# A change to a kernel

A Trainium2 kernel in raw Bass. Each change is traced through the code before it is run; then its result is given, and at the end why.

## The inputs

From the reference program:

~~~python
D_MODEL = 1024
BATCH = 1
SEQ = 128
DEPTH = 1
DEC_BATCH = 1
DEC_SEQ = 512
PAST_LEN = 128
GRID_W = 64
HEAD_DIM = 64
N_HEADS = 12
N_KV_HEADS = 4
GQA_GROUP = N_HEADS // N_KV_HEADS
ATTN_DIM = N_HEADS * HEAD_DIM
KV_DIM = N_KV_HEADS * HEAD_DIM
F_GROUPS = 4
F_HD = 64
F_DIM = F_GROUPS * F_HD
MIX_DIM = F_DIM + ATTN_DIM
IN_DIM = F_DIM + ATTN_DIM + 2 * KV_DIM
WINDOW = 128
Q_BLOCK = 128
ROPE_THETA = 10000.0
N_EXPERTS = 64
TOP_K = 8
N_EXPERT_GROUPS = 8
TOPK_GROUPS = 4
EXPERT_DIM = 256
SHARED_DIM = 256
ROUTED_SCALE = 2.5
MOE_BLOCK = 128
EPS = 1e-6
kernel_name = 'hybrid_fourier_swa_moe_diffusion_step'
_drawn_inputs = setup_inputs
def setup_inputs(seed: int = 0) -> dict:
    key = jax.random.key(seed)
    ks = jax.random.split(key, 24)
    f32 = jnp.float32
    def nrm(k, shape, scale):
        return jax.random.normal(k, shape, f32) * scale
    D = D_MODEL
    return {
        'x_prompt': nrm(ks[0], (BATCH, SEQ, D), 1.0),
        'x_sample': nrm(ks[1], (DEC_BATCH, DEC_SEQ, D), 1.0),
        'cache_k': nrm(ks[2], (DEC_BATCH, DEPTH, PAST_LEN, N_KV_HEADS, HEAD_DIM), 1.0),
        'cache_v': nrm(ks[3], (DEC_BATCH, DEPTH, PAST_LEN, N_KV_HEADS, HEAD_DIM), 1.0),
        'c': nrm(ks[4], (DEC_BATCH, D), 1.0),
        'c_ctx': nrm(ks[5], (D,), 1.0),
        'w_mod': nrm(ks[6], (DEPTH, D, 6 * D), 0.5 * D ** -0.5),
        'b_mod': nrm(ks[7], (DEPTH, 6 * D), 0.02),
        'norm1': 1.0 + nrm(ks[8], (DEPTH, D), 0.05),
        'w_in': nrm(ks[9], (DEPTH, D, IN_DIM), D ** -0.5),
        'w_fourier': nrm(ks[10], (DEPTH, F_GROUPS, F_HD, F_HD), F_HD ** -0.5),
        'sink': nrm(ks[11], (DEPTH, N_HEADS), 0.5),
        'w_out': nrm(ks[12], (DEPTH, MIX_DIM, D), MIX_DIM ** -0.5),
        'norm2': 1.0 + nrm(ks[13], (DEPTH, D), 0.05),
        'w_router': nrm(ks[14], (DEPTH, D, N_EXPERTS), D ** -0.5),
        'router_bias': nrm(ks[15], (DEPTH, N_EXPERTS), 0.01),
        'w_gate': nrm(ks[16], (DEPTH, N_EXPERTS, D, EXPERT_DIM), D ** -0.5),
        'w_up': nrm(ks[17], (DEPTH, N_EXPERTS, D, EXPERT_DIM), D ** -0.5),
        'w_down': nrm(ks[18], (DEPTH, N_EXPERTS, EXPERT_DIM, D), EXPERT_DIM ** -0.5),
        'ws_gate': nrm(ks[19], (DEPTH, D, SHARED_DIM), D ** -0.5),
        'ws_up': nrm(ks[20], (DEPTH, D, SHARED_DIM), D ** -0.5),
        'ws_down': nrm(ks[21], (DEPTH, SHARED_DIM, D), SHARED_DIM ** -0.5),
        'norm_f': 1.0 + nrm(ks[22], (D,), 0.05),
    }
def setup_inputs(seed=0):
    import zlib
    import numpy as np
    out = dict(_drawn_inputs(seed))
    spreads = {}
    factors = {'sink': 8.0}
    for name, (base, spread) in spreads.items():
        noise = np.random.default_rng([zlib.crc32(name.encode()), seed]).standard_normal(out[name].shape)
        drawn = base * np.exp(spread * noise) if base else spread * noise
        out[name] = __import__('jax').numpy.asarray(drawn.astype(out[name].dtype))
    for name, factor in factors.items():
        out[name] = (out[name] * factor).astype(out[name].dtype)
    return out
~~~

## The kernel

This version passes the check below. Parts that the changes do not touch are left out, as marked.

~~~python
from contextlib import ExitStack
import numpy as np
import concourse.bass as bass
from concourse import mybir
F32 = mybir.dt.float32
BF16 = mybir.dt.bfloat16
I32 = mybir.dt.int32
U32 = mybir.dt.uint32
ALU = mybir.AluOpType
ACT = mybir.ActivationFunctionType
AX = mybir.AxisListType.X
P = 128
D = 1024
KD = D // P
LAT = 4
T = 1 + LAT
NTOK = T * P
# ... lines 18 to 22 left out
E = 64
# ... lines 24 to 29 left out
R = 32
# ... lines 31 to 47 left out
TILES = tuple((n, u) for n, r in enumerate(ORDER) for u in range(UNITS[r]))
NQ = len(TILES) // 4
LAST = tuple((FIRST[n] + UNITS[r] - 1) // 4 for n, r in enumerate(ORDER))
XGROUPS = 14
XBLK = 4 * XGROUPS
NT = NQ + XBLK
SLOTS = 5
RBUF = 12
# ... lines 56 to 65 stand in the diff
    keep = np.zeros((P, C_N), np.float32)
    keep[:, C_ID:C_ID + P] = np.eye(P)
# ... lines 68 to 75 left out
    keep[:, C_COL] = a
    keep[:E, C_COL + 1] = key
# ... lines 78 to 83 stand in the diff
            tiles[ORDER[TILES[4 * b + j][0]], j, b] = 1.0
# ... lines 85 to 114 left out
def build(nc, x_prompt, x_sample, cache_k, cache_v, c, c_ctx, w_mod, b_mod, norm1, w_in, w_fourier, sink,
# ... lines 116 to 118 left out
    with ctx:
        def sb(name, shape, dt=F32):
# ... lines 121 to 127 stand in the diff
        xs = sb("xs", [P, T, D])
        reg_h = sb("reg_h", [P, 5120])
        reg_p = sb("reg_p", [P, 7680])
        reg_b = sb("reg_b", [P, 6144])
        reg_y = sb("reg_y", [P, 2560])
        def view(reg, off, *dims):
            n = int(np.prod(dims))
            v = reg[:, off:off + n]
            if len(dims) == 2:
                v = v.rearrange("p (a b) -> p a b", a=dims[0])
            if len(dims) == 3:
                v = v.rearrange("p (a b c) -> p a b c", a=dims[0], b=dims[1])
            return v
# ... lines 141 to 170 left out
        m_cs = view(reg_b, 4864, 2, 2, P)
        g1bc = view(ring, slot(0) + 4096, 2, D)
# ... lines 173 to 178 stand in the diff
        def halves(reg, off, n):
# ... lines 180 to 185 left out
        h2row = view(reg_y, 0, 2, D)
        b_oh = [halves(reg, off, 2 * TOPK * NT).rearrange("p (k v b) -> p k v b", k=TOPK, v=2)
                for reg, off in ((reg_h, 4224), (reg_y, 0))]
# ... lines 189 to 195 stand in the diff
        gm = view(reg_p, 6656, T, E)
        gate_s = view(reg_p, 6976, NQ + 1)
        gate_x = reg_p[:, 6976 + NQ:6976 + NQ + 1]
# ... lines 199 to 205 stand in the diff
        h_t = view(reg_y, 2048, 2, 2 * P)
        keep = sb("keep", [P, C_N])
        ident, ones, iota = keep[:, C_ID:C_ID + P], keep[:, C_ONE:C_ONE + P], keep[:, C_IOTA:C_IOTA + P]
# ... lines 209 to 248 left out
        ecol = view(reg_b, 3904, NT)
        pick = view(reg_b, 4224, 2, E)
# ... lines 251 to 266 left out
        shift = view(reg_b, 4832, E)
# ... lines 268 to 275 stand in the diff
        s_x = sem("tokens_in")
# ... lines 277 to 296 left out
        s_a2 = sem("a2_steps")
# ... lines 298 to 337 left out
        s_x2 = sem("outproj_read")
# ... lines 339 to 345 stand in the diff
        s_r = sem("logits_done")
        s_re = sem("logit_exp_ready")
        s_gm = sem("gates_ready")
        s_gmo = sem("gates_out")
        s_mm = sem("expert_mask_ready")
        s_rt = sem("routing_products_done")
# ... lines 352 to 362 left out
        s_tab = sem("tables_ready")
# ... lines 364 to 368 left out
        s_she = sem("shared_h_t_ready")
        s_shd = sem("shared_down_done")
        s_shm = sem("shared_gated")
        s_shx = sem("shared_added")
# ... lines 373 to 381 stand in the diff
        s_ht = sem("block_h_transposed")
        s_he = sem("block_h_t_ready")
        s_y = sem("block_down_done")
        s_ya = sem("block_y_by_act")
        s_yb = sem("block_y_by_dve")
        s_yo = [sem(f"scattered{i}") for i in range(2)]
        s_gc = sem("block_gates_ready")
        s_rowl = sem("last_token_row_in")
        s_du = sem("second_rows_summed_by_dve")
        s_zero = sem("zero_rows_out")
        s_kept = sem("kept_block_tokens_ready")
        s_epe = sem("extra_block_steps_by_pe")
        s_eact = sem("extra_block_steps_by_act")
        s_edve = sem("extra_block_steps_by_dve")
# ... lines 396 to 413 left out
        homes = (view(ring, slot(3), SLOT), view(ring, slot(0), SLOT), view(ring, slot(1), SLOT), view(reg_p, 0, SLOT),
                 view(ring, slot(2), SLOT))
# ... lines 416 to 419 left out
        def at_least(eng, s, value):
            if not isinstance(value, int) or value > 0:
                eng.wait_ge(s, value)
        def w_gu(home):
            return home[:, 0:4096].rearrange("p (w k f) -> p k w f", w=2, k=KD)
        def w_dn(home):
            return home[:, 4096:SLOT].rearrange("p (k n) -> p k n", k=2)
        n_even, n_odd = (NQ + 1) // 2, NQ // 2
# ... lines 428 to 452 left out
        KEPT = NQ - 2
        def scattered(b):
# ... lines 455 to 462 stand in the diff
        wmod_v = w_mod[0].rearrange("(p k) n -> p k n", p=P)
# ... lines 464 to 467 left out
        def _(sp):
# ... lines 469 to 524 left out
            def load_down(n, e):
                sp.dma_start(homes[n % SLOTS][:, 4096:SLOT], rows_of(wd_v, e)).then_inc(s_dn[n % SLOTS], 16)
# ... lines 527 to 529 left out
            sp.dma_start(ring[:, o + 4096:o + SLOT], ws_down[0].rearrange("(p k) n -> p (k n)", p=P)).then_inc(s_ring[SHARED], 16)
# ... lines 531 to 536 stand in the diff
# ... lines 537 to 542 left out
# ... lines 543 to 549 stand in the diff
                sp.wait_ge(s_g, LAST[n - SLOTS] + 1)
                load_gate_up(n, e[n])
            def next_down(n):
                sp.wait_ge(s_y, LAST[n - SLOTS] + 1)
# ... lines 554 to 565 left out
            groups = sp.value_load(trip[0:1, 0:1], min_val=0, max_val=XGROUPS)
            with sp.If(groups > 0):
                with sp.Fori(0, XGROUPS) as i:
                    with sp.If(i < groups):
# ... lines 570 to 576 stand in the diff
            sp.wait_ge(s_y, KEPT)
            sp.wait_ge(s_yo[0], 16 * (n_even - 1))
            sp.wait_ge(s_yo[1], groups * 64 + 16 * (n_odd - 1))
            sp.wait_ge(s_zero, 32)
# ... lines 581 to 599 left out
        def _(pool):
# ... lines 601 to 622 left out
            for cond in range(2):
                pool.tensor_tensor(a2bc[:, cond, :], a2bc[:, cond, :], n2bc, ALU.mult).then_inc(s_a2, 1)
# ... lines 625 to 717 stand in the diff
# ... lines 718 to 721 left out
            act.dma_start(keep[:], keep_c).then_inc(s_small, 16)
# ... lines 723 to 857 left out
            def shared_silu(t):
# ... lines 859 to 863 left out
                act.copy(up[:, t % 2, :], bank[2 + t % 2][:, F:2 * F])
# ... lines 865 to 875 stand in the diff
                act.copy(h2t[:, t, 0:4, :], bank[4][:, :].rearrange("p (a b) -> p a b", a=4)).then_inc(s_t2a, 1)
            logit_exp(T - 1)
            act.dma_start(nfbc, norm_f.rearrange("(a n) -> a n", a=1).to_broadcast([P, D])).then_inc(s_nf, 16)
            def shared_h_t(t):
                act.wait_ge(s_sht, t + 1)
                if t >= 2:
                    act.wait_ge(s_shd, t - 1)
                act.copy(h_t[:, t % 2, :], bank[4][:, 0:2 * P]).then_inc(s_she, 1)
# ... lines 884 to 890 stand in the diff
# ... lines 891 to 906 left out
# ... lines 907 to 928 stand in the diff
                act.activation(sg[:, p, :], bank[2 + p][:, 0:F], ACT.Silu).then_inc(s_sg, 1)
# ... lines 930 to 952 stand in the diff
            groups = act.value_load(trip[0:1, 0:1], min_val=0, max_val=XGROUPS)
            with act.If(groups > 0):
# ... lines 955 to 974 stand in the diff
            for t in range(T):
                act.wait_ge(s_x3, t + 1)
                act.activation(squared, xs[:, t, :], ACT.Square,
                               accum_out=ssq[:, 2 * T + t:2 * T + t + 1]).then_inc(s_ssq, 1)
# ... lines 979 to 982 left out
        def _(dve):
# ... lines 984 to 1183 left out
            for t in range(T):
# ... lines 1185 to 1205 left out
                if t == T - 1:
                    dve.wait_ge(s_h2a, T)
                    dve.tensor_tensor(h2row[:, t % 2, :], h2row[:, t % 2, :], sh2bc[:, cond, :], ALU.add).then_inc(s_h2, 1)
# ... lines 1209 to 1212 left out
            route(T - 2)
# ... lines 1214 to 1220 stand in the diff
# ... lines 1221 to 1224 left out
            dve.wait_ge(s_rt, 2)
# ... lines 1226 to 1229 left out
            link(dve.scalar_tensor_tensor(by_rank[0:E, 2, :], rank, scal[0:E, 0:1], iota[0:E, 0:E], ALU.is_equal, ALU.mult))
            dve.tensor_reduce(rank_e, by_rank[0:E, 2, :], AX, ALU.add).then_inc(s_ecol, 1)
# ... lines 1232 to 1237 stand in the diff
            link(dve.tensor_scalar(xb[:], over_i[:], 0.0, None, ALU.max))
            link(dve.tensor_tensor_scan(xinc[:], ones[:, 0:E], xb[:], float(NQ), ALU.mult, ALU.add))
# ... lines 1240 to 1249 left out
            link(dve.tensor_scalar(code_i, code.rearrange(flat), -BIG, None, ALU.add))
            link(dve.tensor_single_scalar(part_i, code_i, P - 1, ALU.bitwise_and))
# ... lines 1252 to 1259 stand in the diff
                    dve.wait_ge(s_tb, t - 1)
                    dve.wait_ge(s_oh, t - 1)
                    dve.wait_ge(s_ohr, t - 1)
                with nc.allow_low_precision("zeros, ones and tokens under 128 are exact"):
                    dve.tensor_tensor(hit, iota[:, 0:NT].unsqueeze(1).to_broadcast([P, TOPK, NT]),
                                      block_f[:, t, :].unsqueeze(2).to_broadcast([P, TOPK, NT]), ALU.is_equal).then_inc(s_hit, 1)
                    dve.wait_ge(s_hit, t + 1)
                    dve.tensor_scalar(blocks[:, :, 1, :], hit, scal[:, 0:1], None, ALU.mult)
                    dve.tensor_tensor(place, iota.unsqueeze(1).to_broadcast([P, TOPK, P]),
                                      place_f[:, t, :].unsqueeze(2).to_broadcast([P, TOPK, P]), ALU.is_equal).then_inc(s_oh, 1)
            link(dve.tensor_scalar(x_cmp, xinc, scal[:, 4:5], None, ALU.is_le))
            dve.tensor_reduce(x_e, x_cmp, AX, ALU.add).then_inc(s_ecol, 1)
            dve.wait_ge(s_tb, T)
            link(dve.tensor_copy(row_p, bank[6][:, NT:2 * NT]))
# ... lines 1274 to 1280 stand in the diff
            dve.tensor_copy(trip[:], tripn[:])
            dve.wait_ge(s_rt, 5)
# ... lines 1283 to 1288 stand in the diff
                dve.wait_ge(s_shd, t + 1)
                at_least(dve, s_shx, t)
                for hf in range(2):
                    cols = slice(512 * hf, 512 * hf + 512)
                    last = dve.tensor_tensor(sh_tmp[:, cols], bank[SHARED_BANKS[t][hf]][:, :], g2bc[:, min(t, 1), cols], ALU.mult)
# ... lines 1294 to 1306 stand in the diff
                dve.wait_ge(s_gc, cb + 1)
# ... lines 1308 to 1316 stand in the diff
            def gated(b, p):
                dve.wait_ge(s_sg, b + 1)
                at_least(dve, s_ht, b - 1)
                dve.tensor_tensor(hh[:, p, :], sg[:, p, :], bank[2 + p][:, F:2 * F], ALU.mult).then_inc(s_h, 1)
            def y_out(b):
                y_half(b, b % 2, scattered(b), gate_s[:, b:b + 1], y_banks(b)[1])
            def kept_tokens():
# ... lines 1324 to 1329 left out
                for i in range(2):
                    for t in range(T):
# ... lines 1332 to 1355 stand in the diff
            with dve.If(groups > 0):
                with dve.Fori(0, XGROUPS) as i:
# ... lines 1358 to 1372 stand in the diff
            dve.wait_ge(s_nf, 16)
# ... lines 1374 to 1379 left out
            def first_rows(t):
                rows = token_rows(4 * t)
# ... lines 1382 to 1436 left out
        def _(pe):
# ... lines 1438 to 1713 left out
            def gate_up(home, out, x_of, ks=range(KD)):
                w = w_gu(home)
                for k in ks:
                    last = pe.matmul(bank[out][:, :], x_of(k), w[:, k], start=(k == 0), stop=(k == KD - 1))
                return last
            def h_transposes(src):
                v = src.rearrange("p (q j) -> p j q", j=2)
                for j in range(2):
                    last = pe.transpose(bank[4][:, j * P:(j + 1) * P], v[:, j, :], ident)
                return last
# ... lines 1724 to 1730 left out
            def shared_h_t(t):
                pe.wait_ge(s_shh, t + 1)
                at_least(pe, s_she, t)
                h_transposes(sg_up[t]).then_inc(s_sht, 1)
            def shared_down(t):
# ... lines 1736 to 1744 stand in the diff
# ... lines 1745 to 1812 left out
# ... lines 1813 to 1845 stand in the diff
                p = b % 2
                tiles = [n for n, u in TILES[4 * b:4 * b + 4]]
# ... lines 1848 to 1856 stand in the diff
                for hf in range(2):
                    for i in range(2):
                        for j, n in enumerate(tiles):
# ... lines 1860 to 1936 stand in the diff
            pe.wait_ge(s_yb, KEPT + 1)
# ... lines 1938 to 1977 left out
~~~

## The check

Each version is built for the chip and then run in the instruction-level simulator with its race detector on. The run must end, and the outputs must be finite and agree with the reference within bounds. A version can fail by a data race, a semaphore race, a deadlock, NaN or inf, wrong values, a read of memory that it has not written, or a refusal by the build. The simulator fills memory that was never written with NaN and refuses most reads of bytes that still belong to an earlier tile. The race detector takes semaphore waits and drains, with what follows from them, as order. Queue order serves between TensorE's matmuls and transposes, except in the row-tile case below; on another engine it does not order a compute instruction's write after an earlier compute instruction's read, whatever the distance. It also counts as data races, when nothing orders them, two engines on one PSUM bank and 32-partition quadrant, reads included; two matmuls from different row tiles of one tiling mode into one bank and quadrant; and two Pool instructions in which different Q7 cores both read or both write the same 16 partitions, the cores being counted from each operand's start partition. A wait on an engine's compute instruction covers its earlier compute instructions. Most reads of SBUF or PSUM bytes last written under another tensor's name are refused, padding included.

## Change 1, to the kernel above

~~~diff
--- before.py
+++ after.py
@@ -56,10 +56,9 @@
 NROW = NTOK * TOPK
 SLOT = 6144
 LATER = 2 * KD
-ROW = D + E
 BIG = 65536.0
 HIT = 1e30
-C_ID, C_ONE, C_IOTA, C_VT, C_KEY, C_PERM, C_COL, C_N = 0, 128, 256, 384, 392, 456, 520, 525
+C_ID, C_ONE, C_IOTA, C_VT, C_KEY, C_PERM, C_COL, C_N = 0, 128, 256, 384, 392, 456, 520, 526
 D_ROPE, D_DFT, D_C64, D_S64, D_U, D_ML, D_MR, D_N = 0, 512, 768, 896, 1024, 1152, 1280, 1408
 def shape_constants():
     a = np.arange(P)
@@ -78,6 +77,7 @@
     keep[list(ORDER), C_COL + 2] = R * np.array(FIRST)
     keep[list(ORDER), C_COL + 3] = -R * (np.array(FIRST) + np.array([UNITS[r] for r in ORDER]))
     keep[:, C_COL + 4] = a + NQ
+    keep[:, C_COL + 5] = a // R
     tiles = np.zeros((E, 4, NQ), np.float32)
     for b in range(NQ):
         for j in range(4):
@@ -121,7 +121,9 @@
             return ctx.enter_context(nc.sbuf_tensor(name, shape, dt))
         def sem(name):
             return ctx.enter_context(nc.semaphore(name))
-        h2_dram = nc.dram_tensor("h2_rows", (NTOK, ROW), F32, kind="Internal").ap()
+        h2_dram = nc.dram_tensor("h2_rows", (NTOK, D), F32, kind="Internal").ap()
+        h2_quarters = h2_dram.rearrange("t (g q) -> (t g) q", g=4)
+        gates_dram = nc.dram_tensor("gate_rows", (NTOK, E), F32, kind="Internal").ap()
         y_dram = nc.dram_tensor("expert_rows", (NROW, D), F32, kind="Internal").ap()
         mod_dram = nc.dram_tensor("mod_rows", (6, 2, D), F32, kind="Internal").ap()
         ring = sb("ring", [P, 4 * SLOT])
@@ -173,6 +175,7 @@
         a2bc = view(ring, slot(1) + 4096, 2, D)
         sh2bc = view(reg_b, 2048, 2, D)
         n2bc = view(reg_b, 4096, D)
+        h2perm = view(reg_b, 4096, D)
         g2bc = view(reg_b, 0, 2, D)
         nfbc = view(reg_b, 2048, D)
         h2t = view(reg_p, 0, T, KD * P).rearrange("p t (k q) -> p t k q", k=KD)
@@ -189,7 +192,8 @@
         hits = [halves(reg, off, TOPK * NT).rearrange("p (k b) -> p k b", k=TOPK) for reg, off in ((reg_h, 3200), (reg_y, 1024))]
         row_p = view(reg_h, 3712, NT)
         tile_i = view(reg_h, 3840, NT).bitcast(U32)
-        xg = view(reg_h, 0, 2, ROW)
+        xq = view(reg_h, 0, 2, D)
+        xgate = view(reg_h, 2 * D, 2, E)
         xg_t = view(reg_h, 2176, 2, KD * P)
         hh = view(reg_h, 4224, 2, F)
         sg = view(reg_p, 6144, 2, F)
@@ -199,7 +203,8 @@
         yb = view(reg_y, 0, 2, D)
         token_hit = (view(reg_b, 5120, T, P), view(reg_b, 3072, T, P))
         token_at = view(reg_b, 4944, 2, T)
-        xt_x = xg[:, 0, 0:D]
+        xt_x = xq[:, 0, :]
+        quarter_at = view(reg_p, 7168, 4, NT).bitcast(U32)
         zeros = view(reg_b, 5120, D)
         gated_sum = view(reg_h, 0, D)
         squared = view(reg_h, D, D)
@@ -268,8 +273,9 @@
         x_cmp = view(reg_b, 4608, E)
         row_i = sb("row_i", [P, NT], U32)
         tok_i = sb("tok_i", [P, NT], U32)
-        tokc = sb("tokc", [P, 2], U32)
-        rowc = sb("rowc", [P, 2], U32)
+        tok_f = sb("tok_f", [P, NT])
+        tokc = sb("tokc", [P, 5], U32)
+        rowc = sb("rowc", [P, 1], U32)
         bank = [ctx.enter_context(nc.psum_tensor(f"bank{i}", [P, 512], F32)) for i in range(8)]
         s_c = sem("conditions_in")
         s_small = sem("small_inputs_in")
@@ -339,7 +345,8 @@
         s_x2r = sem("x2_ready")
         s_h2a = sem("h2_rows_scaled")
         s_h2 = sem("h2_rows_ready")
-        s_h2o = [sem(f"h2_rows_out{i}") for i in range(2)]
+        s_h2p = sem("h2_rows_in_quarters")
+        s_h2o = sem("h2_rows_out")
         s_t2 = sem("h2_transposed")
         s_t2a = sem("h2t_by_act")
         s_t2b = sem("h2t_by_dve")
@@ -373,9 +380,9 @@
         s_xg = [sem(f"gathered{i}") for i in range(2)]
         s_idx = sem("pool_index_copied")
         s_pool = sem("pool_wait_passed")
-        s_xt = sem("block_transposed")
-        s_xa = sem("block_t_by_act")
-        s_xb = sem("block_t_by_dve")
+        s_tokf = sem("row_tokens_ready")
+        s_rep = sem("row_tokens_spread")
+        s_xb = sem("block_rows_transposed")
         s_g = sem("block_gate_up_done")
         s_sg = sem("block_silu_ready")
         s_h = sem("block_h_ready")
@@ -455,8 +462,6 @@
             return 16 * (b // 2)
         def y_banks(b):
             return (0, 1) if b == KEPT else (5, 6)
-        def xt_banks(b):
-            return (5, 6) if b >= 2 and b % 2 == 0 and b < KEPT else (0, 1)
         wg_v = w_gate.rearrange("l e (p k) f -> (l e) p (k f)", p=P)
         wu_v = w_up.rearrange("l e (p k) f -> (l e) p (k f)", p=P)
         wd_v = w_down.rearrange("l e (p k) n -> (l e) p (k n)", p=P)
@@ -531,6 +536,9 @@
             sp.wait_ge(s_mta, 2 * T)
             for cond in range(2):
                 broadcast(g2bc[:, cond, :], mod_dram[5, cond:cond + 1, :], s_g2)
+            for t in range(T):
+                sp.wait_ge(s_h2p, t + 1)
+                sp.dma_start(h2_dram[t * P:(t + 1) * P, :], h2perm).then_inc(s_h2o, 16)
             sp.wait_ge(s_op, 2 * T)
             sp.wait_ge(s_x2, 2 * T)
             sp.wait_ge(s_h2a, T)
@@ -543,7 +551,7 @@
             load_gate_up(3, e[3])
             sp.wait_ge(s_shg, T)
             load_down(3, e[3])
-            sp.wait_ge(s_xg[0], 16)
+            sp.wait_ge(s_xg[0], 80)
             load_gate_up(4, e[4])
             def next_gate_up(n):
                 e[n] = sp.value_load(eid[0:1, n:n + 1], min_val=0, max_val=E - 1)
@@ -570,7 +578,7 @@
                         for j in range(4):
                             x = sp.value_load(eid[0:1, bass.ds(i * 4 + E + j, 1)], min_val=0, max_val=E - 1)
                             sp.wait_ge(s_y, KEPT)
-                            sp.wait_ge(s_epe, i * 16 + 4 * j + 1)
+                            sp.wait_ge(s_epe, i * 12 + 3 * j + 1)
                             sp.dma_start(homes[4][:, 0:2048], rows_of(wg_v, x)).then_inc(s_xw, 16)
                             sp.dma_start(homes[4][:, 2048:4096], rows_of(wu_v, x)).then_inc(s_xw, 16)
                             sp.dma_start(homes[4][:, 4096:SLOT], rows_of(wd_v, x)).then_inc(s_xw, 16)
@@ -625,93 +633,88 @@
             for cond in range(2):
                 pool.wait_ge(s_a2, cond + 1)
                 pool.tensor_tensor(a2bc[:, cond, :], a2bc[:, cond, :], n2bc, ALU.add).then_inc(s_a2, 1)
+            pool.wait_ge(s_a2, 4)
+            def quarters_first(t):
+                pool.wait_ge(s_h2, t + 1)
+                at_least(pool, s_h2o, 16 * t)
+                pool.tensor_copy(h2perm.rearrange("p (g k i) -> p g k i", g=4, k=KD),
+                                 h2row[:, t % 2, :].rearrange("p (g i k) -> p g k i", g=4, k=KD)).then_inc(s_h2p, 1)
             for t in range(T - 1):
                 pool.wait_ge(s_x2, 2 * t + 2)
                 pool.tensor_tensor(xs[:, t, :], xs[:, t, :], x2_tmp, ALU.add).then_inc(s_x2r, 1)
                 pool.wait_ge(s_h2a, t + 1)
                 pool.tensor_tensor(h2row[:, t % 2, :], h2row[:, t % 2, :], sh2bc[:, min(t, 1), :], ALU.add)\
                     .then_inc(s_h2, 1)
+                quarters_first(t)
+            quarters_first(T - 1)
             for t in range(T):
                 pool.wait_ge(s_shs, t + 1)
                 pool.tensor_tensor(sg_up[t], sg_up[t], up[:, t % 2, :], ALU.mult).then_inc(s_shh, 1)
-            pool.wait_ge(s_tab, 1)
-            for b in range(2):
-                pool.tensor_copy(tokc[:, b:b + 1], tok_i[:, b:b + 1]).then_inc(s_idx, 1)
-            pool.wait_ge(s_h2o[0], 48)
-            pool.wait_ge(s_h2o[1], 32)
+            pool.wait_ge(s_tab, 2)
+            pool.wait_ge(s_h2o, 16 * T)
             pool.wait_ge(s_gmo, 16)
-            def gather(p):
-                pool.indirect_dma_start(out=xg[:, p, :], out_offset=None, in_=h2_dram,
-                                        in_offset=bass.IndirectOffsetOnAxis(ap=tokc[:, p:p + 1], axis=0),
+            def gather(p, quarters, tokens):
+                for j in range(4):
+                    pool.indirect_dma_start(out=xq[:, p, 2 * P * j:2 * P * (j + 1)], out_offset=None, in_=h2_quarters,
+                                            in_offset=bass.IndirectOffsetOnAxis(ap=quarters(j), axis=0),
+                                            bounds_check=4 * NTOK - 1, oob_is_err=False).then_inc(s_xg[p], 16)
+                pool.indirect_dma_start(out=xgate[:, p, :], out_offset=None, in_=gates_dram,
+                                        in_offset=bass.IndirectOffsetOnAxis(ap=tokens, axis=0),
                                         bounds_check=NTOK - 1, oob_is_err=False).then_inc(s_xg[p], 16)
-            def scatter(cb, p, copied, earlier, by_act=None, by_dve=None):
-                at_least(pool, s_yo[p], earlier)
-                pool.sem_inc(s_pool, 1)
-                pool.tensor_copy(rowc[:, p:p + 1], row_i[:, bass.ds(cb, 1)]).then_inc(s_idx, 1)
-                pool.wait_ge(*(by_act or (s_ya, cb + 1)))
-                pool.wait_ge(*(by_dve or (s_yb, cb + 1)))
-                pool.wait_ge(s_idx, copied)
-                pool.sem_inc(s_pool, 1)
-                pool.indirect_dma_start(out=y_dram, out_offset=bass.IndirectOffsetOnAxis(ap=rowc[:, p:p + 1], axis=0),
+            def next_gather(b):
+                if b < NQ:
+                    if b >= 2:
+                        pool.wait_ge(s_xb, b - 1)
+                        pool.wait_ge(s_gc, b - 1)
+                    gather(b % 2, lambda j: quarter_at[:, j, b:b + 1], tok_i[:, b:b + 1])
+            def scatter(p, rows):
+                pool.indirect_dma_start(out=y_dram, out_offset=bass.IndirectOffsetOnAxis(ap=rows, axis=0),
                                         in_=yb[:, p, :], in_offset=None,
                                         bounds_check=NROW - 1, oob_is_err=False).then_inc(s_yo[p], 16)
-            COPIES = 2 * NQ + 1
-            pool.wait_ge(s_idx, 2)
-            gather(0)
-            gather(1)
-            copies = [2]
-            def next_gather(b):
-                if b < NQ:
-                    pool.wait_ge(s_xt, b - 1)
-                    pool.wait_ge(s_gc, b - 1)
-                    pool.tensor_copy(tokc[:, b % 2:b % 2 + 1], tok_i[:, b:b + 1]).then_inc(s_idx, 1)
-                    copies[0] += 1
-                    pool.wait_ge(s_idx, copies[0])
-                    gather(b % 2)
             def next_scatter(b):
-                copies[0] += 1
-                scatter(b, b % 2, copies[0], scattered(b))
-            next_gather(2)
-            next_gather(3)
+                pool.wait_ge(s_ya, b + 1)
+                pool.wait_ge(s_yb, b + 1)
+                scatter(b % 2, row_i[:, b:b + 1])
+            for b in range(3):
+                next_gather(b)
             pool.wait_ge(s_sht, T)
             pool.memset(zeros, 0.0).then_inc(s_idx, 1)
+            pool.wait_ge(s_idx, 1)
             for b in (KEPT, KEPT + 1):
-                pool.tensor_copy(rowc[:, b % 2:b % 2 + 1], row_i[:, b:b + 1]).then_inc(s_idx, 1)
-            copies[0] += 3
-            pool.wait_ge(s_idx, copies[0])
-            for p in range(2):
-                pool.indirect_dma_start(out=y_dram, out_offset=bass.IndirectOffsetOnAxis(ap=rowc[:, p:p + 1], axis=0),
+                pool.indirect_dma_start(out=y_dram, out_offset=bass.IndirectOffsetOnAxis(ap=row_i[:, b:b + 1], axis=0),
                                         in_=zeros, in_offset=None,
                                         bounds_check=NROW - 1, oob_is_err=False).then_inc(s_zero, 16)
-            for b in range(0, NQ, 2):
-                if b == 2:
-                    pool.wait_ge(s_zero, 32)
-                if b:
-                    next_scatter(b - 2)
-                    if b - 1 < KEPT:
-                        next_scatter(b - 1)
+            next_gather(3)
+            pool.wait_ge(s_zero, 32)
+            for b in range(KEPT):
                 next_gather(b + 4)
-                next_gather(b + 5)
+                next_scatter(b)
             pool.wait_ge(s_trip, 1)
             groups = pool.value_load(trip[0:1, 0:1], min_val=0, max_val=XGROUPS)
             with pool.If(groups > 0):
                 with pool.Fori(0, XGROUPS) as i:
                     with pool.If(i < groups):
                         for j in range(4):
-                            b, done = i * 4 + NQ + j, i * 8 + COPIES + 2 * j
-                            pool.wait_ge(s_xt, KEPT + 1)
-                            pool.wait_ge(s_gc, KEPT + 1)
-                            pool.wait_ge(s_epe, i * 16 + 4 * j + 1)
+                            b, done = i * 4 + NQ + j, i * 12 + 1 + 3 * j
+                            pool.wait_ge(s_xb, NQ)
+                            pool.wait_ge(s_gc, NQ)
+                            pool.wait_ge(s_epe, i * 12 + 3 * j + 1)
                             pool.wait_ge(s_edve, i * 16 + 4 * j + 1)
+                            pool.wait_ge(s_yo[1], i * 64 + 16 * (n_odd - 1 + j))
                             pool.sem_inc(s_pool, 1)
-                            pool.tensor_copy(tokc[:, 1:2], tok_i[:, bass.ds(b, 1)]).then_inc(s_idx, 1)
-                            pool.wait_ge(s_idx, done + 1)
+                            pool.tensor_copy(tokc[:, 0:4], quarter_at[:, :, bass.ds(b, 1)].rearrange("p j b -> p (j b)"))\
+                                .then_inc(s_idx, 1)
+                            pool.tensor_copy(tokc[:, 4:5], tok_i[:, bass.ds(b, 1)]).then_inc(s_idx, 1)
+                            pool.tensor_copy(rowc[:], row_i[:, bass.ds(b, 1)]).then_inc(s_idx, 1)
+                            pool.wait_ge(s_idx, done + 3)
                             pool.sem_inc(s_pool, 1)
-                            gather(1)
-                            scatter(b, 1, done + 2, i * 64 + 16 * (n_odd - 1 + j),
-                                    (s_eact, i * 16 + 4 * j + 5), (s_edve, i * 16 + 4 * j + 5))
-            pool.wait_ge(s_xg[0], 16 * n_even)
-            pool.wait_ge(s_xg[1], groups * 64 + 16 * n_odd)
+                            gather(1, lambda q: tokc[:, q:q + 1], tokc[:, 4:5])
+                            pool.wait_ge(s_eact, i * 12 + 3 * j + 4)
+                            pool.wait_ge(s_edve, i * 16 + 4 * j + 5)
+                            pool.sem_inc(s_pool, 1)
+                            scatter(1, rowc[:])
+            pool.wait_ge(s_xg[0], 80 * n_even)
+            pool.wait_ge(s_xg[1], groups * 320 + 80 * n_odd)
         @block.scalar
         def _(act):
             n_chain = [0]
@@ -865,11 +868,9 @@
                 act.activation(sg_up[t], bank[2 + t % 2][:, 0:F], ACT.Silu).then_inc(s_shs, 1)
             for t in range(T):
                 if t >= 2:
-                    act.wait_ge(s_h2o[t % 2], 16 * (t // 2))
+                    act.wait_ge(s_h2p, t - 1)
                     act.wait_ge(s_t2, 2 * (t - 1))
                 norm2_of(t)
-                act.wait_ge(s_h2, t + 1)
-                act.dma_start(h2_dram[t * P:(t + 1) * P, 0:D], h2row[:, t % 2, :]).then_inc(s_h2o[t % 2], 16)
                 if t:
                     logit_exp(t - 1)
                 act.wait_ge(s_t2, 2 * t + 1)
@@ -884,7 +885,7 @@
             shared_silu(0)
             shared_silu(1)
             act.wait_ge(s_gm, T)
-            act.dma_start(h2_dram[:, D:ROW].rearrange("(t p) e -> p t e", t=T), gm).then_inc(s_gmo, 16)
+            act.dma_start(gates_dram.rearrange("(t p) e -> p t e", t=T), gm).then_inc(s_gmo, 16)
             act.wait_ge(s_rt, 4)
             act.copy(eid[:, 0:E], bank[7][0:1, 256:256 + E]).then_inc(s_eid, 1)
             def rows_of(t):
@@ -907,22 +908,17 @@
             shared_silu(4)
             shared_h_t(1)
             shared_h_t(2)
-            def xt_half(b, p, source=bank[0]):
-                act.wait_ge(s_xt, b + 1)
-                act.copy(xg_t[:, p, 0:512], source[:, :]).then_inc(s_xa, 1)
             def h_t_out(cb, p):
                 act.wait_ge(s_ht, cb + 1)
-                act.copy(h_t[:, p, :], bank[4][:, 0:2 * P]).then_inc(s_he, 1)
+                at_least(act, s_y, cb - 1)
+                act.copy(h_t[:, p, :], bank[4][:, 2 * P * p:2 * P * p + 2 * P]).then_inc(s_he, 1)
             def y_half(cb, p, scattered, gate, source=5):
                 act.wait_ge(s_y, cb + 1)
                 at_least(act, s_yo[p], scattered)
                 act.wait_ge(s_gc, cb + 1)
                 act.activation(yb[:, p, 0:512], bank[source][:, :], ACT.Copy, scale=gate).then_inc(s_ya, 1)
-            act.wait_ge(s_tab, 1)
-            xt_half(0, 0)
             shared_h_t(3)
             shared_h_t(4)
-            xt_half(1, 1)
             def silu(b, p):
                 act.wait_ge(s_g, b + 1)
                 at_least(act, s_h, b - 1)
@@ -930,23 +926,14 @@
             def y_out(b):
                 y_half(b, b % 2, scattered(b), gate_s[:, b:b + 1], y_banks(b)[0])
             act.sem_inc(s_eact, 1)
-            for b in range(0, KEPT - 1, 2):
-                if b == 2:
+            silu(0, 0)
+            act.wait_ge(s_shd, T)
+            for b in range(1, KEPT):
+                h_t_out(b - 1, (b - 1) % 2)
+                silu(b, b % 2)
+                if b == 1:
                     act.wait_ge(s_shx, T)
-                if b:
-                    y_out(b - 2)
-                silu(b, 0)
-                if b:
-                    y_out(b - 1)
-                silu(b + 1, 1)
-                h_t_out(b, 0)
-                for n in range(b + 2, b + 4):
-                    xt_half(n, n % 2, bank[xt_banks(n)[0]])
-                h_t_out(b + 1, 1)
-            y_out(KEPT - 3)
-            silu(KEPT - 1, 0)
-            y_out(KEPT - 2)
-            xt_half(KEPT + 1, 0, bank[xt_banks(KEPT + 1)[0]])
+                y_out(b - 1)
             h_t_out(KEPT - 1, 0)
             y_out(KEPT - 1)
             act.wait_ge(s_trip, 1)
@@ -955,20 +942,17 @@
                 with act.Fori(0, XGROUPS) as i:
                     with act.If(i < groups):
                         for j in range(4):
-                            act.wait_ge(s_xt, NQ)
-                            act.wait_ge(s_epe, i * 16 + 4 * j + 2)
-                            act.copy(xt_x[:, 0:512], bank[0][:, :]).then_inc(s_eact, 1)
-                            act.wait_ge(s_epe, i * 16 + 4 * j + 3)
+                            act.wait_ge(s_epe, i * 12 + 3 * j + 2)
                             act.activation(sg[:, 0, :], bank[2][:, 0:F], ACT.Silu).then_inc(s_eact, 1)
-                            act.wait_ge(s_epe, i * 16 + 4 * j + 4)
+                            act.wait_ge(s_epe, i * 12 + 3 * j + 3)
                             act.copy(h_t[:, 0, :], bank[4][:, 0:2 * P]).then_inc(s_eact, 1)
-                            act.wait_ge(s_epe, i * 16 + 4 * j + 5)
+                            act.wait_ge(s_epe, i * 12 + 3 * j + 4)
                             act.wait_ge(s_yo[1], i * 64 + 16 * (n_odd - 1 + j))
                             act.wait_ge(s_edve, i * 16 + 4 * j + 3)
                             act.activation(yb[:, 1, 0:512], bank[5][:, :], ACT.Copy, scale=gate_x).then_inc(s_eact, 1)
             silu(KEPT, 1)
+            h_t_out(KEPT, 1)
             silu(KEPT + 1, 0)
-            h_t_out(KEPT, 1)
             y_half(KEPT, 1, groups * 64 + scattered(KEPT), gate_s[:, KEPT:KEPT + 1], y_banks(KEPT)[0])
             h_t_out(KEPT + 1, 0)
             y_out(KEPT + 1)
@@ -1214,7 +1198,7 @@
             gates(T - 2)
             route(T - 1)
             cnt, cnt_col = bank[1][:, 0:E], bank[7][0:E, 128:129]
-            scal = keep[:, C_COL:C_COL + 5]
+            scal = keep[:, C_COL:C_COL + 6]
             dve.wait_ge(s_rt, 1)
             dve.tensor_scalar(key_col[0:E], cnt_col, float(E), scal[0:E, 1:2], ALU.mult, ALU.add)
             link(dve.scalar_tensor_tensor(key_row, cnt, float(E), keep[:, C_KEY:C_KEY + E], ALU.mult, ALU.add))
@@ -1232,6 +1216,7 @@
             placed = bank[0][:, 0:T * E].rearrange("p (t e) -> p t e", t=T)
             ends = view(reg_b, 4544, E)
             dve.wait_ge(s_rt, 3)
+            dve.wait_ge(s_h2o, 16 * T)
             dve.tensor_copy(ends, bank[5][:, 0:E])
             link(dve.scalar_tensor_tensor(over_i[:], bank[5][:, E:2 * E], P - 1.0, count, ALU.add, ALU.add))
             link(dve.tensor_single_scalar(over_i[:], over_i[:], 7, ALU.arith_shift_right))
@@ -1252,8 +1237,7 @@
             link(dve.tensor_copy(place_f.rearrange(flat), part_i))
             link(dve.tensor_single_scalar(part_i, code_i, 7, ALU.logical_shift_right))
             link(dve.tensor_copy(block_f.rearrange(flat), part_i))
-            dve.wait_ge(s_h2o[0], 48)
-            dve.wait_ge(s_h2o[1], 32)
+            dve.wait_ge(s_h2p, T)
             for t in range(T):
                 place, blocks, hit = a_oh[t % 2], b_oh[t % 2], hits[t % 2]
                 if t >= 2:
@@ -1274,7 +1258,11 @@
             link(dve.scalar_tensor_tensor(row_i[:], bank[6][:, 0:NT], float(NROW), row_p, ALU.add, ALU.add))
             link(dve.tensor_scalar(tile_i, row_i[:], 10, 7, ALU.logical_shift_right, ALU.logical_shift_left))
             link(dve.tensor_single_scalar(tok_i[:], row_i[:], P - 1, ALU.bitwise_and))
+            dve.tensor_tensor(tok_f[:], tok_i[:], tile_i, ALU.add).then_inc(s_tokf, 1)
             dve.tensor_tensor(tok_i[:], tok_i[:], tile_i, ALU.bitwise_or).then_inc(s_tab, 1)
+            dve.wait_ge(s_rep, 1)
+            dve.tensor_scalar(quarter_at[:, :, 0:NQ], bank[6][:, 2 * NT:2 * NT + 4 * NQ].rearrange("p (j b) -> p j b", j=4),
+                              4.0, scal[:, 5:6], ALU.mult, ALU.add).then_inc(s_tab, 1)
             link(dve.tensor_scalar(xall[:], xinc[0:1, E - 1:E], -float(NQ), None, ALU.add))
             link(dve.tensor_scalar(tripf[:], iota[0:1, 0:XGROUPS], 4.0, xall[:], ALU.mult, ALU.is_lt))
             link(dve.tensor_reduce(tripn[:], tripf[:], AX, ALU.add))
@@ -1283,6 +1271,9 @@
             dve.tensor_scalar(eid[:, E:E + XBLK], bank[5][0:1, 0:XBLK], float(E - 1), None, ALU.min).then_inc(s_trip, 1)
             for j in range(4):
                 dve.tensor_copy(ecol[R * j:R * j + R, 0:NQ], bank[7][R * j:R * j + R, j * NQ:(j + 1) * NQ])
+            dve.wait_ge(s_rt, 6)
+            dve.tensor_scalar(quarter_at[:, :, NQ:NT], bank[7][:, 4 * NQ + XBLK:4 * NQ + 5 * XBLK].rearrange("p (j b) -> p j b", j=4),
+                              4.0, scal[:, 5:6], ALU.mult, ALU.add)
             link(dve.tensor_copy(ecol[:, NQ:NT], bank[7][:, 4 * NQ:4 * NQ + XBLK]))
             dve.wait_ge(s_g2, 32)
             def shared_sum(t):
@@ -1294,13 +1285,13 @@
                 last.then_inc(s_shm, 1)
                 dve.wait_ge(s_shm, t + 1)
                 dve.tensor_tensor(xs[:, t, :], xs[:, t, :], sh_tmp, ALU.add).then_inc(s_shx, 1)
-            def xt_half(b, p, source=bank[1]):
-                dve.wait_ge(s_xt, b + 1)
-                dve.tensor_copy(xg_t[:, p, 512:1024], source[:, :]).then_inc(s_xb, 1)
-            def block_gates(b, p, expert, gate):
-                dve.wait_ge(s_xt, b + 1)
-                dve.scalar_tensor_tensor(pick[:, p, :], iota[:, 0:E], expert, xg[:, p, D:ROW], ALU.is_equal, ALU.mult,
-                                         accum_out=gate).then_inc(s_gc, 1)
+            def x_in(b):
+                p = b % 2
+                dve.wait_ge(s_xg[p], 80 * (b // 2 + 1))
+                at_least(dve, s_g, b - 1)
+                dve.transpose(xg_t[:, p, :], xq[:, p, :]).then_inc(s_xb, 1)
+                dve.scalar_tensor_tensor(pick[:, p, :], iota[:, 0:E], ecol[:, b:b + 1], xgate[:, p, :], ALU.is_equal, ALU.mult,
+                                         accum_out=gate_s[:, b:b + 1]).then_inc(s_gc, 1)
             def y_half(cb, p, scattered, gate, source=6):
                 dve.wait_ge(s_y, cb + 1)
                 at_least(dve, s_yo[p], scattered)
@@ -1308,9 +1299,6 @@
                 dve.tensor_scalar(yb[:, p, 512:1024], bank[source][:, :], gate, None, ALU.mult).then_inc(s_yb, 1)
             shared_sum(0)
             shared_sum(1)
-            def x_in(b):
-                xt_half(b, b % 2, bank[xt_banks(b)[1]])
-                block_gates(b, b % 2, ecol[:, b:b + 1], gate_s[:, b:b + 1])
             x_in(0)
             shared_sum(2)
             x_in(1)
@@ -1332,24 +1320,15 @@
                         last = dve.tensor_scalar(token_hit[i][:, t, :], iota, token_at[:, i, t:t + 1], None, ALU.is_equal)
                 last.then_inc(s_kept, 1)
             dve.sem_inc(s_edve, 1)
-            for b in range(0, KEPT - 1, 2):
+            for b in range(KEPT):
+                gated(b, b % 2)
+                if b < 2:
+                    shared_sum(3 + b)
+                x_in(b + 2)
                 if b == 4:
                     kept_tokens()
-                if b:
-                    y_out(b - 2)
-                gated(b, 0)
-                if b:
+                if b >= 1:
                     y_out(b - 1)
-                gated(b + 1, 1)
-                if b == 0:
-                    shared_sum(3)
-                    shared_sum(4)
-                for n in range(b + 2, b + 4):
-                    x_in(n)
-            y_out(KEPT - 3)
-            gated(KEPT - 1, 0)
-            y_out(KEPT - 2)
-            x_in(KEPT + 1)
             y_out(KEPT - 1)
             dve.wait_ge(s_trip, 1)
             groups = dve.value_load(trip[0:1, 0:1], min_val=0, max_val=XGROUPS)
@@ -1358,15 +1337,15 @@
                     with dve.If(i < groups):
                         for j in range(4):
                             b = i * 4 + NQ + j
-                            dve.wait_ge(s_xt, NQ)
-                            dve.wait_ge(s_epe, i * 16 + 4 * j + 2)
-                            dve.tensor_copy(xt_x[:, 512:1024], bank[1][:, :]).then_inc(s_edve, 1)
-                            dve.wait_ge(s_eact, i * 16 + 4 * j + 1)
-                            dve.scalar_tensor_tensor(pick[:, 1, :], iota[:, 0:E], ecol[:, bass.ds(b, 1)], xg[:, 1, D:ROW],
+                            dve.wait_ge(s_epe, i * 12 + 3 * j + 1)
+                            dve.wait_ge(s_eact, i * 12 + 3 * j + 1)
+                            dve.wait_ge(s_xg[1], i * 320 + 80 * (n_odd + j + 1))
+                            dve.transpose(xt_x, xq[:, 1, :]).then_inc(s_edve, 1)
+                            dve.scalar_tensor_tensor(pick[:, 1, :], iota[:, 0:E], ecol[:, bass.ds(b, 1)], xgate[:, 1, :],
                                                      ALU.is_equal, ALU.mult, accum_out=gate_x).then_inc(s_edve, 1)
-                            dve.wait_ge(s_eact, i * 16 + 4 * j + 3)
+                            dve.wait_ge(s_eact, i * 12 + 3 * j + 2)
                             dve.tensor_tensor(hh[:, 0, :], sg[:, 0, :], bank[2][:, F:2 * F], ALU.mult).then_inc(s_edve, 1)
-                            dve.wait_ge(s_epe, i * 16 + 4 * j + 5)
+                            dve.wait_ge(s_epe, i * 12 + 3 * j + 4)
                             dve.wait_ge(s_yo[1], i * 64 + 16 * (n_odd - 1 + j))
                             dve.wait_ge(s_edve, i * 16 + 4 * j + 3)
                             dve.tensor_scalar(yb[:, 1, 512:1024], bank[6][:, :], gate_x, None, ALU.mult).then_inc(s_edve, 1)
@@ -1736,9 +1715,6 @@
                 pe.wait_ge(s_she, t + 1)
                 if t == 3:
                     pe.wait_ge(s_shm, 3)
-                if t == 4:
-                    pe.wait_ge(s_xa, 2)
-                    pe.wait_ge(s_xb, 2)
                 down(shared, SHARED_BANKS[t], h_t[:, t % 2, :]).then_inc(s_shd, 1)
             def shared_up(t, k0, k1):
                 if t >= 2 and k0 == 0:
@@ -1813,33 +1789,28 @@
             pe.matmul(bank[7][:, 0:4 * NQ], rank_e.to_broadcast([E, P]), tiles[:], start=True, stop=True)
             pe.matmul(bank[7][:, 4 * NQ:4 * NQ + XBLK], x_e.to_broadcast([P, P]), ident[:, 0:XBLK], start=True, stop=True)\
               .then_inc(s_rt, 1)
-            def block_transposes(b, p, gathered, banks=(0, 1)):
-                pe.wait_ge(s_xg[p], gathered)
-                v = xg[:, p, 0:D].rearrange("p (q k) -> p k q", k=KD)
-                for k in range(KD):
-                    last = pe.transpose(bank[banks[k // 4]][:, (k % 4) * P:(k % 4 + 1) * P], v[:, k, :], ident)
-                last.then_inc(s_xt, 1)
-            def x_in(b):
-                if xt_banks(b)[0] == 5:
-                    at_least(pe, s_ya, b - 2)
-                    at_least(pe, s_yb, b - 2)
-                block_transposes(b, b % 2, 16 * (b // 2 + 1), xt_banks(b))
-            def block_h(cb, p):
-                pe.wait_ge(s_h, cb + 1)
-                at_least(pe, s_he, cb)
-                h_transposes(hh[:, p, :]).then_inc(s_ht, 1)
-            def block_gate_up(b):
+            def block_h(b):
+                pe.wait_ge(s_h, b + 1)
+                at_least(pe, s_he, b - 1)
+                v = hh[:, b % 2, :].rearrange("p (c r j) -> p j c r", j=2, r=R)
+                for j in range(2):
+                    for c in range(4):
+                        o = 2 * P * (b % 2) + j * P
+                        last = pe.matmul(bank[4][R * c:R * c + R, o:o + P], v[:, j, c, :], ident, start=True, stop=True)
+                last.then_inc(s_ht, 1)
+            def block_gate_up(b, between=None):
                 p = b % 2
                 tiles = [n for n, u in TILES[4 * b:4 * b + 4]]
-                pe.wait_ge(s_xa, b + 1)
                 pe.wait_ge(s_xb, b + 1)
                 at_least(pe, s_h, b - 1)
                 for n in sorted(set(tiles)):
                     if FIRST[n] >= 4 * b:
                         pe.wait_ge(*gate_up_in(n))
                 for k in range(KD):
+                    if k == KD // 2 and between:
+                        between()
                     for j, n in enumerate(tiles):
-                        last = pe.matmul(bank[2 + p][R * j:R * j + R, :], xg_t[:, p, k * P + R * j:k * P + R * j + R],
+                        last = pe.matmul(bank[2 + p][R * j:R * j + R, :], xg_t[:, p, 8 * R * j + R * k:8 * R * j + R * k + R],
                                          w_gu(homes[n % SLOTS])[:, k], start=(k == 0), stop=(k == KD - 1))
                 last.then_inc(s_g, 1)
             def block_down(b):
@@ -1848,9 +1819,6 @@
                 pe.wait_ge(s_he, b + 1)
                 at_least(pe, s_ya, min(b, KEPT))
                 at_least(pe, s_yb, min(b, KEPT))
-                if (b % 2 == 0 and b < KEPT - 1) or b == KEPT:
-                    pe.wait_ge(s_xa, min(b + 3, NQ))
-                    pe.wait_ge(s_xb, min(b + 3, NQ))
                 for n in sorted(set(tiles)):
                     if FIRST[n] >= 4 * b:
                         pe.wait_ge(*down_in(n))
@@ -1860,77 +1828,67 @@
                             last = pe.matmul(bank[y_banks(b)[hf]][R * j:R * j + R, :], h_t[:, p, i * P + R * j:i * P + R * j + R],
                                              w_dn(homes[n % SLOTS])[:, i, 512 * hf:512 * hf + 512], start=(i == 0), stop=(i == 1))
                 last.then_inc(s_y, 1)
+            pe.wait_ge(s_tokf, 1)
+            for j in range(4):
+                o = 2 * NT + NQ * j
+                for g in range(4):
+                    last = pe.matmul(bank[6][R * g:R * g + R, o:o + NQ], ident[:, R * j:R * j + R], tok_f[:, 0:NQ],
+                                     start=True, stop=True)
+            last.then_inc(s_rep, 1)
+            for j in range(4):
+                o = 4 * NQ + XBLK * (j + 1)
+                for g in range(4):
+                    last = pe.matmul(bank[7][R * g:R * g + R, o:o + XBLK], ident[:, R * j:R * j + R], tok_f[:, NQ:NT],
+                                     start=True, stop=True)
+            last.then_inc(s_rt, 1)
             shared_down(0)
             shared_h_t(2)
             shared_down(1)
             shared_h_t(3)
-            pe.wait_ge(s_tab, 1)
+            pe.wait_ge(s_tab, 2)
             pe.wait_ge(s_trip, 1)
             pe.wait_ge(s_shm, 1)
             shared_down(2)
-            block_transposes(0, 0, 16)
             groups = pe.value_load(trip[0:1, 0:1], min_val=0, max_val=XGROUPS)
             shared_h_t(4)
             pe.sem_inc(s_epe, 1)
             pe.wait_ge(s_shm, 2)
             block_gate_up(0)
-            block_transposes(1, 1, 16)
             shared_down(3)
-            block_gate_up(1)
             shared_down(4)
-            block_h(0, 0)
+            block_gate_up(1, lambda: block_h(0))
             pe.wait_ge(s_shm, 4)
-            x_in(2)
-            block_h(1, 1)
-            pe.wait_ge(s_shm, T)
-            x_in(3)
-            for b in range(2, KEPT - 1, 2):
-                block_down(b - 2)
-                block_gate_up(b)
+            block_down(0)
+            for b in range(2, KEPT):
+                block_gate_up(b, lambda: block_h(b - 1))
                 block_down(b - 1)
-                block_gate_up(b + 1)
-                block_h(b, 0)
-                for n in range(b + 2, b + 4):
-                    x_in(n)
-                block_h(b + 1, 1)
-            block_down(KEPT - 3)
-            block_gate_up(KEPT - 1)
-            block_down(KEPT - 2)
-            pe.wait_ge(s_xa, KEPT + 1)
-            pe.wait_ge(s_xb, KEPT + 1)
-            x_in(KEPT + 1)
-            block_h(KEPT - 1, 0)
+            block_h(KEPT - 1)
             block_down(KEPT - 1)
             with pe.If(groups > 0):
                 with pe.Fori(0, XGROUPS) as i:
                     with pe.If(i < groups):
                         for j in range(4):
                             b = i * 4 + NQ + j
-                            pe.wait_ge(s_xa, NQ)
-                            pe.wait_ge(s_xb, NQ)
-                            pe.wait_ge(s_xg[1], i * 64 + 16 * (n_odd + j + 1))
-                            v = xg[:, 1, 0:D].rearrange("p (q k) -> p k q", k=KD)
-                            for k in range(KD):
-                                last = pe.transpose(bank[k // 4][:, (k % 4) * P:(k % 4 + 1) * P], v[:, k, :], ident)
-                            last.then_inc(s_epe, 1)
-                            pe.wait_ge(s_eact, i * 16 + 4 * j + 2)
                             pe.wait_ge(s_edve, i * 16 + 4 * j + 2)
                             pe.wait_ge(s_xw, i * 192 + 48 * (j + 1))
-                            gate_up(homes[4], 2, lambda k: xt_x[:, k * P:(k + 1) * P]).then_inc(s_epe, 1)
+                            for k in range(KD):
+                                for u in range(4):
+                                    last = pe.matmul(bank[2][R * u:R * u + R, :], xt_x[:, 8 * R * u + R * k:8 * R * u + R * k + R],
+                                                     w_gu(homes[4])[:, k], start=(k == 0), stop=(k == KD - 1))
+                            last.then_inc(s_epe, 1)
                             pe.wait_ge(s_edve, i * 16 + 4 * j + 4)
-                            pe.wait_ge(s_eact, i * 16 + 4 * j + 1)
+                            pe.wait_ge(s_eact, i * 12 + 3 * j + 1)
                             h_transposes(hh[:, 0, :]).then_inc(s_epe, 1)
-                            pe.wait_ge(s_eact, i * 16 + 4 * j + 4)
+                            pe.wait_ge(s_eact, i * 12 + 3 * j + 3)
                             pe.wait_ge(s_ya, KEPT)
                             pe.wait_ge(s_yb, KEPT)
-                            pe.wait_ge(s_eact, i * 16 + 4 * j + 1)
+                            pe.wait_ge(s_eact, i * 12 + 3 * j + 1)
                             pe.wait_ge(s_edve, i * 16 + 4 * j + 1)
                             down(homes[4], (5, 6), h_t[:, 0, :]).then_inc(s_epe, 1)
             block_gate_up(KEPT)
-            block_gate_up(KEPT + 1)
-            block_h(KEPT, 1)
+            block_gate_up(KEPT + 1, lambda: block_h(KEPT))
             block_down(KEPT)
-            block_h(KEPT + 1, 0)
+            block_h(KEPT + 1)
             block_down(KEPT + 1)
             pe.wait_ge(s_kept, 1)
             pe.wait_ge(s_ya, KEPT + 1)
~~~

### Trace

1. Hunks in order.
- `ROW` goes; `C_N` becomes 526; new column `C_COL + 5` holds `a // R`.
- `h2_dram` becomes `(NTOK, D)`, viewed as `h2_quarters`; new `gates_dram`.
- New views: `h2perm` (reg_b 4096..5120), `xq`, `xgate` (reg_h 0..2176), `quarter_at` (reg_p 7168 on); `tok_f`; `tokc` [P,5], `rowc` [P,1].
- Semaphores: `s_h2p`, one `s_h2o`, `s_tokf`, `s_rep`; `s_xt`, `s_xa`, `xt_banks` go.
- SP stores `h2perm`; waits `s_xg[0]` 80; `s_epe` stride 12.
- Pool: `quarters_first`, five DMAs per gather, new gather/scatter order.
- ACT: h2 store and `xt_half` go; `h_t_out` reads bank 4 half `p`; new block loop.
- DVE: `tok_f`, two `quarter_at` writes from banks 6 and 7, `dve.transpose` in `x_in`, new loop.
- PE: `block_h` by column-tile matmuls into bank 4, spread matmuls into banks 6 and 7, `block_h` moved inside `block_gate_up`.

2. Block parity. `y_half(KEPT, 1, ...)` and `h_t_out(KEPT + 1, 0)` make `KEPT` odd, so `NQ` is odd. `quarter_at` needs 4·NT ≤ 512, so NT ≤ 128; the value of NQ depends on `UNITS`, which is left out.

3. `h2perm` path. Pool waits `s_a2` ≥ 4 before overwriting `n2bc`'s bytes, then `s_h2` ≥ t+1 and `s_h2o` ≥ 16t. For t=0 SP stores after `s_h2p` ≥ 1; for t=4 Pool needs 64 and SP brings the total to 80. One store is in flight at a time, so the single `s_h2o` is unambiguous. ACT rewrites `h2row[t % 2]` after `s_h2p` ≥ t−1, the copy of tile t−2. `pick` and `ends` lie inside 4096..5120; `dve.wait_ge(s_h2o, 16 * T)` precedes them.

4. Layout. After the permutation, quarter g position (k,i) holds d = 256g+8i+k. Spread matmul (j,g) puts the token of row 32j+r on partition 32g+r; index 4·tok+g fetches quarter g into `xq` columns 256j+32k+i. The 32×32 block transpose described in the Trainium skill, "VectorE: DVE Perf Modes", then leaves partition 32g+i with d = 8p+k and column 256j+32k+r. That matches `8 * R * j + R * k` and `w_gu`'s `(p k)` rows. Indices agree.

5. `tok_f` and `tok_i`. `dve.tensor_tensor(tok_f[:], tok_i[:], tile_i, ALU.add)` reads `tok_i`; the very next DVE instruction writes `tok_i` with `bitwise_or`, and no wait on `s_tokf` stands between them. Does queue order cover it? The check says that off TensorE queue order does not order a write after an earlier read. This pair is unordered on every run, provided the builder adds no wait, which raw Bass does not.

6. Bank 6 spread. PE writes after `s_tokf` ≥ 1, which follows the linked reads of bank 6 columns 0..2NT. DVE reads after `s_rep` ≥ 1. `shared_down(0)` and `shared_down(1)` are issued before `pe.wait_ge(s_tab, 2)`; `SHARED_BANKS` is left out, so whether they touch bank 6 is not shown.

7. Bank 7 spread. DVE's `ecol` copies read bank 7 after `s_rt` ≥ 5 only. PE's new matmuls into bank 7, columns from `4 * NQ + XBLK`, are ordered after `s_tokf` only, and `s_tokf` is raised before those copies are issued. Are the copies ordered after the new matmuls? `dve.wait_ge(s_rt, 6)` comes after the four copies. `s_rep` is raised before the bank 7 loop starts. So copy j reads quadrant j of bank 7 while PE may write quadrant j. The Trainium skill, "PSUM — Partial Sum Buffer", counts different columns of one bank and quadrant as a collision. Whether 5 is the count of the earlier `s_rt` increments is partly left out; the new wait for 6 treats it so. This is an unordered two-engine access.

8. Bank 4 in the block loop. PE, trip b=2: `block_gate_up(2)` runs `block_h(1)` at k=4, waiting `s_h` ≥ 2 and `at_least(pe, s_he, 0)`, nothing. ACT's `h_t_out(0, 0)` reads bank 4 columns 0..256, all partitions, after `s_ht` ≥ 1. Is `block_h(1)` behind it? `block_down(0)` precedes on PE and waits `s_he` ≥ 1, which closes it. Middle trip b=10: `block_h(9)` follows `block_down(8)` with `s_he` ≥ 9. The first, `block_h(0)`, follows `shared_down(4)` and its `s_she` ≥ 5. At the tail `block_h(KEPT + 1)` follows `block_down(KEPT)`. Ordered throughout. In the extra loop `h_transposes` follows `block_down(KEPT - 1)`, and `block_h(KEPT)` follows `down`, itself behind `s_eact` 3j+3.

9. Banks 5 and 6 against the shared expert. The old order had `pe.wait_ge(s_shm, T)` before any `block_down`; now `block_down(0)` follows only `s_shm` ≥ 4. DVE's `shared_sum(4)` comes after `gated(1)`. If tile 4 uses bank 5 or 6 its result is overwritten unread; the removed t==4 waits on `s_xa`, `s_xb` suggest banks 0 and 1, but the table is left out. `pe.wait_ge(s_shm, 4)`: `shared_sum(3)` follows `gated(0)`, needing `silu(0)` and `s_g` ≥ 1, all earlier. No cycle.

10. Gathers. Pool `next_gather(2)` waits `s_xb`, `s_gc` ≥ 1 from `x_in(0)`, after `shared_sum(1)`, whose `s_shd` ≥ 2 precedes PE's `s_tab` wait. `x_in(b)` waits 80·(b//2+1); the next gather on that parity waits `s_xb` ≥ b+1, so counts cannot mix. Loop: `next_gather(b+4)` needs `x_in(b+2)`, done in DVE trip b; `next_scatter(b)` needs `y_out(b)` in trip b+1, after `x_in(b+3)`, whose gather was issued a trip earlier. `y_out(b)` needs scatter b−2. No deadlock. `xq`, `xgate` are written only after `s_tab` ≥ 2.

11. `xg_t[p]` reuse: `at_least(dve, s_g, b - 1)` covers the matmuls of block b−2. `h_t[p]` reuse: `at_least(act, s_y, cb - 1)`; `act.wait_ge(s_shd, T)` covers the shared reads. `pick[p]` is rewritten by DVE two blocks later, behind the gather that waited `s_gc`.

12. Extra loop counts. PE gives 3 per j, ACT 3, DVE 4, each from a base of 1. Pool's `s_idx` base is 1 from the memset, plus 3 per j: `done + 3` = 12i+3j+4, correct. `s_xg[1]` gains 320 per group, matching the final wait. `xt_x` is written by DVE after `s_xg[1]`, which follows Pool's `s_xb` ≥ NQ.

13. Legality. Column tiles start at partitions 0, 32, 64, 96 with K=128. Bank 6 needs 2NT+4NQ = 6NQ+112 ≤ 512, bank 7 needs 4NQ+280 ≤ 512; both hold for NQ ≤ 58. `tok_f` adds two uint32 inputs below 2^24 into fp32. SBUF grows by about 4·NT bytes per partition. No printed line forces a refusal.

14. Weighing. Two unordered pairs stand in the printed code: the write of `tok_i` after its read in step 5, met first, and the bank 7 access by PE and DVE in step 7 shortly after. Neither depends on data. Counts and layout check out, so a deadlock or wrong values are not expected earlier. The forecast is a data race in the routing-table stretch.

Verdict before the run: it fails with a data race (chance of passing: 7 in 100).

### Result

The version failed with a data race.

~~~text
PsumBankConflict: PSUM bank conflict (core 0): DVE READ(bank7) and the earlier PE WRITE(bank7) both use PSUM bank 7, partitions 0-31, and nothing orders them: the earlier instruction is PE instruction #1103 and engine DVE is only synchronized with PE instructions through #1090.
Prior Instruction I-7245 :  PE Matmult out=[dt.float32@bank7_set+420:[[512, 32], [1, 56]]] in=[dt.float32@tok_f_set+49:[[105, 128], [1, 56]], dt.float32@keep_set+96:[[526, 128], [1, 32]]] start_tensor_calc=True stop_tensor_calc=True tile_size=(128, 32) tile_position=(0, 0) 
Current Instruction I-4894 : DVE TensorCopy out=[dt.float32@reg_b_set+3904:[[6144, 32], [1, 49]]] in=[dt.float32@bank7_set:[[512, 32], [1, 49]]] 
~~~

## Trying a fix

Step 7 found this: PE #1103 (column 420, j = 3, g = 0) and the `ecol` copy share `bank7` while DVE is ordered only through #1090, raising `s_rep`. The `s_rt` wait for 6 must precede the copies. Step 5's `tok_i` overwrite needs `s_tokf`.

~~~diff
--- before.py
+++ after.py
@@ -1260,4 +1260,5 @@
             link(dve.tensor_single_scalar(tok_i[:], row_i[:], P - 1, ALU.bitwise_and))
             dve.tensor_tensor(tok_f[:], tok_i[:], tile_i, ALU.add).then_inc(s_tokf, 1)
+            dve.wait_ge(s_tokf, 1)
             dve.tensor_tensor(tok_i[:], tok_i[:], tile_i, ALU.bitwise_or).then_inc(s_tab, 1)
             dve.wait_ge(s_rep, 1)
@@ -1270,7 +1271,7 @@
             dve.wait_ge(s_rt, 5)
             dve.tensor_scalar(eid[:, E:E + XBLK], bank[5][0:1, 0:XBLK], float(E - 1), None, ALU.min).then_inc(s_trip, 1)
+            dve.wait_ge(s_rt, 6)
             for j in range(4):
                 dve.tensor_copy(ecol[R * j:R * j + R, 0:NQ], bank[7][R * j:R * j + R, j * NQ:(j + 1) * NQ])
-            dve.wait_ge(s_rt, 6)
             dve.tensor_scalar(quarter_at[:, :, NQ:NT], bank[7][:, 4 * NQ + XBLK:4 * NQ + 5 * XBLK].rearrange("p (j b) -> p j b", j=4),
                               4.0, scal[:, 5:6], ALU.mult, ALU.add)
~~~

All bank 7 reads by DVE now follow the last spread matmul, and the overwrite of `tok_i` follows its read. PE raises `s_rt` to 6 before it waits for `s_tab`, `s_trip` or `s_shm`, so the earlier wait closes no cycle. No count changes. The rewritten block and extra loops have not yet been reached, and left-out shared banks or overlaps may still hide a fault there. Chance of passing: 72 in 100.

The patched version passed the check.

The run confirms the order of `dve.wait_ge(s_rt, 6)` before the copies, in the simulator, since the patched version was not run on a chip. That move cures the fault and gives up overlap of copies and spread matmuls. No run shows that `tok_i` "needs `s_tokf`", so that wait may be more order than needed. "All bank 7 reads by DVE" is false: `cnt_col` is read after `dve.wait_ge(s_rt, 1)`.

## Why change 1 failed

Two engines on one PSUM bank and 32-partition quadrant need an order even when their columns are disjoint. The check counts this, and the Trainium skill, "PSUM — Partial Sum Buffer", states the same rule. Before the change `dve.wait_ge(s_rt, 5)` was enough: no later write to bank 7 is printed there.

By that page a chip raises `PSUM_COLLISION` and may return wrong reads when the accesses overlap in time.

The trace in hindsight. Step 7 found the reported pair, but step 14 put the `tok_i` pair first. The failing run passed that pair, which stands earlier in DVE's order, and reported bank 7, so step 5's "unordered on every run" is not borne out. What orders or excuses the pair is not printed, and the patched version, which adds a wait there, does not settle it. Step 7's "after `s_rt` ≥ 5 only" is loose, since the copies also follow `s_rep` ≥ 1; its finding stands.

The message fixes NQ = 49 and NT = 105, so step 13's banks need 406 and 476 of 512 columns. Steps 6 and 9 rested on the left-out `SHARED_BANKS`; the patched version closes those doubts for the simulator only.

To carry over. When a change adds matmuls into free columns of a PSUM bank, list every ScalarE and VectorE access, read or write, to that bank in the quadrants written, old ones included. Waits or drains, with what follows from them, must order each of them before or after every new matmul that writes its quadrant.
